# A change to a kernel

A Trainium2 kernel in Tile. Each change is traced through the code before it is run; then its result is given, and at the end why.

## The inputs

From the reference program:

~~~python
D_MODEL = 1024
BATCH = 1
SEQ = 1024
DEPTH = 1
DEC_BATCH = 8
DEC_SEQ = 1
PAST_LEN = 8192
PAGE_SIZE = 128
SB_HEADS = 8
SB_HEAD_DIM = 64
SB_WIDTH = SB_HEADS * SB_HEAD_DIM
SB_BLOCK = 128
SB_BIAS_INIT = -8.0
GLA_HEADS = 4
GLA_HEAD_K = 64
GLA_HEAD_V = 128
GLA_K_WIDTH = GLA_HEADS * GLA_HEAD_K
GLA_V_WIDTH = GLA_HEADS * GLA_HEAD_V
GLA_GATE_RANK = 16
GLA_TAU = 16.0
GLA_CHUNK = 64
D_FF = 4 * D_MODEL
ALPHA = (2.0 * DEPTH) ** 0.25
BETA = (8.0 * DEPTH) ** -0.25
LN_EPS = 1e-5
GN_EPS = 1e-6
IN_SPLITS = (SB_WIDTH, SB_WIDTH, SB_WIDTH, GLA_K_WIDTH, GLA_K_WIDTH, GLA_V_WIDTH, GLA_V_WIDTH,
             GLA_GATE_RANK, D_MODEL, D_MODEL)
N_IN = 3 * SB_WIDTH + 2 * GLA_K_WIDTH + 2 * GLA_V_WIDTH + GLA_GATE_RANK + 2 * D_MODEL
kernel_name = "stickbreak_gla_deepnorm_adaln_step"
_first_inputs = setup_inputs
_narrow_inputs = setup_inputs
~~~

The reference program's inputs, by name, type and shape:

~~~text
x_prompt: float32 [1, 1024, 1024]
x_sample: float32 [8, 1, 1024]
cache_k: float32 [1, 640, 128, 8, 64]
cache_v: float32 [1, 640, 128, 8, 64]
state_gla: float32 [1, 8, 4, 64, 128]
page_table: int32 [8, 64]
c_prompt: float32 [1, 1024]
c_sample: float32 [8, 1024]
w_ada: float32 [1, 1024, 6144]
b_ada: float32 [1, 6144]
w_in: float32 [1, 1024, 5136]
sb_bias: float32 [1, 8]
w_gla_g2: float32 [1, 16, 256]
b_gla_g: float32 [1, 256]
gla_norm_g: float32 [1, 128]
w_up_a: float32 [1, 512, 1024]
w_up_b: float32 [1, 512, 1024]
w_o: float32 [1, 1024, 1024]
ln1_g: float32 [1, 1024]
ln1_b: float32 [1, 1024]
w_ff1: float32 [1, 1024, 4096]
w_ff2: float32 [1, 4096, 1024]
ln2_g: float32 [1, 1024]
ln2_b: float32 [1, 1024]
~~~

## The kernel

This version passes the check below. Parts that the changes do not touch are left out, as marked.

~~~python
import heapq
from contextlib import ExitStack
import numpy as np
import concourse.bass as bass
import concourse.tile as tile
from concourse import mybir
from concourse._compat import with_exitstack
F32 = mybir.dt.float32
F32R = mybir.dt.float32r
I32 = mybir.dt.int32
U8 = mybir.dt.uint8
AF = mybir.ActivationFunctionType
ALU = mybir.AluOpType
AX = mybir.AxisListType
PSUM = bass.MemoryType.PSUM
P = 128
# ... lines 17 to 21 left out
ALPHA = 2.0 ** 0.25
LN_EPS = 1e-5
GN_EPS = 1e-6
C_Q, C_K, C_V = 0, 512, 1024
# ... lines 26 to 34 stand in the diff
    def spawn(self, gen, lag=0.0):
        heapq.heappush(self.q, (self.t + lag, self.n, gen, None))
        self.n += 1
    def one(self):
        due, n, gen, cond = heapq.heappop(self.q)
        self.t = max(self.t, due)
        if cond is not None and not cond():
            heapq.heappush(self.q, (self.t + 0.5, n, gen, cond))
            return
        w = next(gen, "end")
        if w != "end":
            lag, cond = (0.0, w) if callable(w) else (w or 0.0, None)
            heapq.heappush(self.q, (self.t + lag, n, gen, cond))
    def due(self, budget=1.5):
        until = self.t + budget
        polled = 0
# ... lines 51 to 73 stand in the diff
            self.one()
@with_exitstack
def tile_trunk_step(ctx: ExitStack, tc: tile.TileContext, i: dict, o: dict):
    nc = tc.nc
    V, S, G, E = nc.vector, nc.scalar, nc.gpsimd, nc.tensor
    cp = ctx.enter_context(tc.tile_pool(name="cp", bufs=1))
    sb = ctx.enter_context(tc.tile_pool(name="sb", bufs=1))
    ps = ctx.enter_context(tc.tile_pool(name="ps", bufs=1, space=PSUM))
# ... lines 82 to 88 stand in the diff
        return sb.tile([P, 512], F32R, tag="b1", name=name, bufs=16)
    def b2(name):
        return sb.tile([P, 512], F32R, tag="b2", name=name, bufs=16)
    def small(shape, name, dt=F32):
        return sb.tile(list(shape), dt, tag="small", name=name, bufs=5)
    def lns(shape, name):
        return sb.tile(list(shape), F32, tag="lns", name=name, bufs=10)
    def raw(shape, name):
        return sb.tile(list(shape), F32, tag="raw", name=name, bufs=N_RAW)
    def kvt(shape, name):
        return sb.tile(list(shape), F32, tag="kv", name=name, bufs=N_KV)
    def dk(shape, name):
        return sb.tile(list(shape), F32, tag="dk", name=name, bufs=4)
    def p_mm(shape=(P, 512), name="pmm"):
        return ps.tile(list(shape), F32, tag="mm", name=name, bufs=2)
    def p_z(shape=(P, 512), name="pz"):
        return ps.tile(list(shape), F32, tag="z", name=name, bufs=2)
    def p_big(x, shape=(P, 512), name="pbig"):
        return (p_mm, p_z)[x % 2](shape, name)
    def p_tr(shape=(P, 512), name="ptr"):
        return ps.tile(list(shape), F32, tag="tr", name=name, bufs=2)
    flow = Flow()
    def mm(out, lhsT, rhs, start, stop, **kw):
        n = 1
        for x in out.shape[1:]:
            n *= x
        passes, m = (1, 128) if lhsT.dtype == F32R else (4, max(32, out.shape[0]))
        flow.t += max(0.03, n * passes / 2400.0 * (m / 128.0 if m < 128 else 1.0))
        return E.matmul(out, lhsT, rhs, start=start, stop=stop, **kw)
# ... lines 118 to 122 left out
    w_ada, w_in = i["w_ada"][0], i["w_in"][0]
    w_up = (i["w_up_a"][0], i["w_up_b"][0])
# ... lines 125 to 137 left out
    d_gv = [[tc.dram_tile([512, 256], F32, name=f"d_gv{n}{c}") for c in range(2)] for n in range(2)]
    d_o = [[[tc.dram_tile([P, 512], F32, name=f"d_o{x}{k}{n}") for n in range(2)] for k in range(4)] for x in range(2)]
# ... lines 140 to 144 left out
    ident = cp.tile([P, P], F32, name="ident")
    G.memset(ident, 0.0)
    G.affine_select(ident, ident, [[-1, P]], ALU.not_equal, 1.0, base=0, channel_multiplier=1)
    sel = cp.tile([P, 8], F32, name="sel")
# ... lines 149 to 173 left out
    gmask = cp.tile([P, 4, P], U8, name="gmask")
    V.tensor_copy(gmask, gm_f[:, None, :].to_broadcast([P, 4, P]))
    hm_f = hk([P, 512], "hm_f")
    V.memset(hm_f, 0.0)
    for q in range(4):
        V.tensor_copy(
            hm_f[32 * q : 32 * q + 8].rearrange("p (h d) -> p h d", d=64),
            ident[0:8, 0:8, None].to_broadcast([8, 8, 64]),
# ... lines 182 to 190 stand in the diff
    nc.scalar.dma_start(bias_b, i["sb_bias"][0].partition_broadcast(P))
    nbias_b = cp.tile([P, HS], F32, name="nbias_b")
    V.tensor_scalar(nbias_b, bias_b, -1.0, None, ALU.mult)
    bias_c = cp.tile([P, 2], F32, name="bias_c")
    for h in range(HS):
        nc.scalar.dma_start(bias_c[16 * h : 16 * h + 16, 0:1], i["sb_bias"][0, h : h + 1].partition_broadcast(16))
    V.tensor_scalar(bias_c[:, 1:2], bias_c[:, 0:1], -1.0, None, ALU.mult)
    gnorm = cp.tile([P, 1], F32, name="gnorm")
# ... lines 199 to 206 stand in the diff
            idx[32 * g : 32 * g + 32].rearrange("p (b j) -> p b j", b=NB),
            i["page_table"].rearrange("b (j a) -> a b j", a=4)[g].partition_broadcast(32),
        )
    pid = cp.tile([P, 1], I32, name="pid")
# ... lines 211 to 213 left out
    V.tensor_tensor(idx, idx, pid.to_broadcast([P, NB * 16]), ALU.add)
    def ln_stats(xs, n):
# ... lines 216 to 228 left out
    def split(src, hi, lo, eng=None):
        S.activation(hi, src, AF.Copy)
        (eng or G).tensor_tensor(lo, src, hi.bitcast(F32), ALU.subtract)
    def load_split(src_ap, a, b, name):
        r = raw([P, a, b], name)
        nc.sync.dma_start(r, src_ap)
        h = sb.tile([P, a, b], F32R, tag="whi", name=name + "h", bufs=N_W)
        lo = sb.tile([P, a, b], F32R, tag="wlo", name=name + "l", bufs=N_W)
        split(r, h, lo)
        return r, h, lo
    def w_cols(w, c0, n):
        return w[:, c0 : c0 + n].rearrange("(k p) c -> p k c", p=P)
# ... lines 241 to 250 left out
    done = set()
# ... lines 252 to 260 left out
    def ada(g):
        for j in range(4):
            c0 = 2048 * g + 512 * j
            nc.scalar.dma_start(ada_acc[32 * j : 32 * j + 32], i["b_ada"][0, c0 : c0 + 512].partition_broadcast(32))
        pa = p_mm(name="pa") if g == 0 else None
        for k in range(8):
            r = kvt([P, 2048], "ra")
            nc.sync.dma_start(r, w_ada[P * k : P * k + P, 2048 * g : 2048 * g + 2048])
            if g:
                yield ADA_LAG
                pa = p_tr(name="pa")
# ... lines 272 to 291 left out
        if g in (1, 2):
            j0 = 0 if g == 1 else 2
            for j in range(2):
                jj = j0 + j
# ... lines 296 to 303 stand in the diff
        for k in range(8):
            pt = p_tr([P, 4, P], "pT")
            for t in range(4):
                turn(pt[:, t, :], xts[t][k // 4][:, P * (k % 4) : P * (k % 4) + P], ident)
            evac(k, pt.rearrange("p a b -> p (a b)"))
    def sample_T(xs, scale, shift, dst):
        pt = p_tr([P, 8, 8], "psT")
        for k in range(8):
            turn(pt[:, k, :], xs[k // 4][0:8, P * (k % 4) : P * (k % 4) + P], ident[0:8, 0:8])
        t = small([P, 2, 4, 8], "tsT")
# ... lines 314 to 323 left out
            xw = sb.tile([P, D], F32, tag=("whi", "wlo")[t % 2], name="xw", bufs=N_W)
# ... lines 325 to 332 left out
    xst = raw([8, D], "xst")
    nc.scalar.dma_start(xst, x_s)
    xsn = [hk([8, 512], f"xsn{h}") for h in range(2)]
    normed(xsn, (xst[:, 0:512], xst[:, 512:1024]), 8)
    for _ in ada0:
        pass
    sample_T(xsn, ada_smp("sc1"), ada_smp("sh1"), hsT)
    for n in range(2):
        for k in range(8):
            t = xnT[n][k]
# ... lines 343 to 350 stand in the diff
        for k in range(8):
            mm(p[:m], w[0][:, k, c], hhi[k][n], start=k == 0, stop=False)
            mm(p[:m], w[1][:, k, c], hhi[k][n], start=False, stop=False)
            mm(p[:m], w[0][:, k, c], hlo[k][n], start=False, stop=k == 7)
            if k % 2 and k < 7:
                yield
        return p[:m]
    def smp(r, n, slot, nat=None):
        pp = p_tr([P, P], "psm")
        for kk in range(2):
            for j in range(4):
                k = 4 * kk + j
                mm(pp[32 * j : 32 * j + 32, :n], hsT[:, k, :], r[:, k, :n], start=kk == 0, stop=kk == 1)
        part = small([P, P], "part")
        S.activation(part[:, :n], pp[:, :n], AF.Copy)
        def rest():
            if slot is not None:
                p2 = p_tr([P, 8], "ps2")
                mm(p2[:n, 0:8], part[:, :n], sel, start=True, stop=True)
                S.activation(sT[:n, slot, :], p2[:n, 0:8], AF.Copy)
                done.add(("sT", slot))
            if nat is not None:
                p3 = p_tr([8, P], "ps3")
                mm(p3[:, :n], sel, part[:, :n], start=True, stop=True)
                nat(p3[:, :n])
            yield 0.0
        flow.spawn(rest(), SLAG)
    def nat_proj(c0, out, scr, nat, slot=None):
        def sums(part, cc):
            p3 = p_tr([8, 256], "ps3n")
            mm(p3, sel, part, start=True, stop=True)
            V.tensor_copy(nat[:, 256 * cc : 256 * cc + 256], p3)
            if slot is not None:
                p2 = p_tr([P, 2, 8], "pgv")
                for c in range(2):
                    mm(p2[:, c, :], part[:, P * c : P * c + P], sel, start=True, stop=True)
                V.tensor_copy(sT[:, slot + 2 * cc : slot + 2 * cc + 2, :], p2)
            done.add(("nats", c0, cc))
            yield 0.0
        for cc in range(2):
            c1 = c0 + 256 * cc
            ws = []
            pn = p_tr([P, 256], "pns")
            for kk in range(2):
                r, h, lo = load_split(
                    w_in[512 * kk : 512 * kk + 512, c1 : c1 + 256].rearrange("(k p) c -> p k c", p=P), 4, 256, "wn"
                )
                for k in range(4):
                    mm(pn[32 * k : 32 * k + 32], hsT[:, 4 * kk + k, :], r[:, k, :], start=kk == 0, stop=kk == 1)
                ws.append((h, lo))
            part = hk([P, 256], "partn")
            S.activation(part, pn, AF.Copy)
            flow.spawn(sums(part, cc), SLAG)
            for t in range(8):
                n, c = t // 4, slice(P * (t % 4), P * (t % 4) + P)
                p = p_big(t, [P, 256])
                for k in range(8):
                    h, lo = ws[k // 4]
                    mm(p, hhi[k][n][:, c], h[:, k % 4, :], start=k == 0, stop=False)
                    mm(p, hhi[k][n][:, c], lo[:, k % 4, :], start=False, stop=False)
                    mm(p, hlo[k][n][:, c], h[:, k % 4, :], start=False, stop=k == 7)
                    if k == 3:
                        yield
                vt = hk([P, 256], "vnat")
                S.activation(vt, p, AF.Copy)
                if out is not None:
                    nc.scalar.dma_start(out[P * t : P * t + P, 256 * cc : 256 * cc + 256], vt)
                nc.scalar.dma_start(scr[n][cc][P * (t % 4) : P * (t % 4) + P, :], vt)
                yield
            done.add(("nat", c0, cc))
    for c in range(4):
        r = raw([P, 8, P], "wq")
        nc.sync.dma_start(r, w_cols(w_in, C_Q + P * c, P))
        def to_q(p, c=c):
            S.activation(q_nat[:, P * c : P * c + P], p, AF.Copy)
            done.add(("q", c))
        smp(r, P, None, to_q)
    osT = cp.tile([P, 4, 32], F32, name="osT")
    V.memset(osT, 0.0)
    def gather(src, b, j, name):
        t = kvt([P, 2048], name)
        G.indirect_dma_start(t, None, src, bass.IndirectOffsetOnAxis(ap=idx[:, 16 * b + j : 16 * b + j + 1], axis=0))
        return t
# ... lines 434 to 452 stand in the diff
        for r in range(4):
            turn(pt[:, r, :], z[:, r].rearrange("p h j -> p (h j)"), ident)
        sg = dk([P, 512], "sgd")
        kp = dk([P, 513], "kpd")
        V.memset(kp[:, 512:513], 1.0)
        for dst, bcol, sc in ((sg, 0, 0.125), (kp, 1, -0.125)):
            S.activation(
                dst[:, 0:512].rearrange("c (p r) -> c r p", r=4), pt, AF.Sigmoid,
                bias=bias_c[:, bcol : bcol + 1], scale=sc,
            )
        V.tensor_tensor_scan(
            kp[:, 0:512][:, ::-1], kp[:, 0:512][:, ::-1], zcol.to_broadcast([P, 512]), 1.0, ALU.mult, ALU.max
        )
        yield 7.0
# ... lines 467 to 480 stand in the diff
        yield 6.0
        wT = dk([P, 4, 16, 8], "wT")
        pt = p_tr([P, 4, P], "pwT")
        for r in range(4):
            turn(pt[:, r, :], sg.rearrange("c (p r) -> c r p", r=4)[:, r, :], ident)
        S.activation(wT.rearrange("p r j h -> p r h j"), pt.rearrange("p r (h j) -> p r h j", h=8), AF.Copy)
        done.add(("kp", b))
        flow.spawn(v_task(b, wT), 1.0)
    def v_task(b, wT):
# ... lines 490 to 512 left out
        po = p_tr([P, 4], "posT")
# ... lines 514 to 520 left out
        rg = slice(64 * h2, 64 * h2 + 64)
# ... lines 522 to 524 left out
        for s0 in range(512 * ((n - 1) // 512), -1, -512):
# ... lines 526 to 546 left out
        ws = {}
        for nm, c0 in (("q", C_Q), ("k", C_K)):
# ... lines 549 to 594 left out
    def attn_back(hp, t, h2, ats, vp, ob, need):
        for ent in ats.values():
            sg, _, w = ent
# ... lines 598 to 606 left out
        po = p_z([P, P], "po")
        rg = slice(64 * h2, 64 * h2 + 64)
# ... lines 609 to 617 left out
    def log_sig(dst, x, b, tmp):
        S.activation(tmp, x, AF.Abs, bias=b)
        S.activation(tmp, tmp, AF.Exp, scale=-1.0)
        S.activation(tmp, tmp, AF.Ln, bias=1.0)
        V.tensor_scalar(dst, x, b, 0.0, ALU.add, ALU.min)
        V.tensor_tensor(dst, dst, tmp, ALU.subtract)
    def rms_gate(o_ap, gate, dst, n):
        sq = hk([P, 512], "sq")
        S.activation(sq[:, :n], o_ap, AF.Square)
        yield 3.0
        pm = p_tr()
        mm(pm[:, :n], ones, sq[:, :n], start=True, stop=True)
        S.activation(sq[:, :n], pm[:, :n], AF.Sqrt, bias=eps_gn, scale=1.0 / P)
# ... lines 631 to 644 stand in the diff
        hl = small([P, 8, 16], "wglh", F32R)
# ... lines 646 to 699 stand in the diff
        ki, ke, eb = (fa([P, 512], x) for x in ("ki", "ke", "eb"))
        S.activation(eb, b, AF.Exp, scale=1.0 / 16)
        S.activation(ki, b, AF.Exp, scale=-1.0 / 16)
        b3 = b.rearrange("p (c x) -> p c x", x=64)
        V.tensor_tensor(
# ... lines 705 to 714 stand in the diff
            turn(pt[:, t, :], ke[:, P * t : P * t + P], ident)
        S.activation(ken, pt, AF.Copy)
        gv = [mid([P, 2, 256], f"gv{x}") for x in range(2)]
        for x in range(2):
            nc.sync.dma_start(gv[x], d_gv[n][hp][256 * x : 256 * x + 256, :].rearrange("(t p) c -> p t c", p=P))
        sa = [hk([P, 4, P], f"sa{x}") for x in range(2)]
        V.tensor_copy(sa[0][:, 0, :], s_car[hp])
        yield 4.0
        for half in range(2):
            pu = p_tr([P, 4, P], "pu")
            for cc in range(4):
# ... lines 726 to 733 left out
                V.scalar_tensor_tensor(
                    nxt, sa[c // 4][:, c % 4, :], eb[:, 64 * c + 63 : 64 * c + 64], pu[:, cc, :], ALU.mult, ALU.add
                )
            yield 2.0
        if n == 1:
            nc.scalar.dma_start(ns_p[2 * hp : 2 * hp + 2].rearrange("h k v -> (h k) v"), s_car[hp])
        yield 2.0
        for h2 in range(2):
            rg = slice(64 * h2, 64 * h2 + 64)
            pa = p_tr([P, 4, P], "patt")
# ... lines 744 to 759 stand in the diff
                    ci = 2 * t + x
                    mm(
# ... lines 762 to 778 stand in the diff
                    s0[hp][x], st0[4 * x : 4 * x + 4, 2 * hp : 2 * hp + 2].rearrange("b h k v -> (h k) b v")
                )
        gs = hk([P, 512], "gs")
# ... lines 782 to 785 left out
        ot = gs[:, 160:192].rearrange("p (a c b) -> p a c b", a=2, b=8)
        sr = gs[:, 192:224].rearrange("p (h b) -> p h b", b=8)
# ... lines 788 to 794 stand in the diff
        S.activation(inv, la, AF.Exp, scale=-1.0 / 16)
        V.scalar_tensor_tensor(qd, qT, 0.125, dec_, ALU.mult, ALU.mult)
        V.tensor_tensor(inv, inv, kT2, ALU.mult)
        V.tensor_tensor(inv, inv, qd, ALU.mult)
        for dst, src in ((qm, qd), (am, inv)):
            V.memset(dst, 0.0)
            for h2 in range(2):
                rg = slice(64 * h2, 64 * h2 + 64)
                V.tensor_copy(dst[rg, :, :, h2], src[rg])
        yield 5.0
        pa = p_tr([P, 32], "patts")
        mm(pa, ones, am.rearrange("p a b c -> p (a b c)"), start=True, stop=True)
        pi = p_z([P, 32], "pinter")
        for hp in range(2):
            for b in range(8):
                mm(pi[:, 16 * hp + 2 * b : 16 * hp + 2 * b + 2], s0[hp][b // 4][:, b % 4, :], qm[:, hp, b, :], start=True, stop=True)
        gvT = sT[:, SL_GV : SL_GV + 4, :].rearrange("p (a c) b -> p a c b", a=2)
        V.tensor_tensor(ot, pa.rearrange("p (a b c) -> p a c b", a=2, b=8), gvT, ALU.mult)
        V.tensor_tensor(ot, pi.rearrange("p (a b c) -> p a c b", a=2, b=8), ot, ALU.add)
        grT = sT[:, SL_GR : SL_GR + 4, :]
        S.activation(sr, grT, AF.Sigmoid)
        V.tensor_tensor(sr, sr, grT, ALU.mult)
# ... lines 817 to 822 stand in the diff
                pv = p_tr([P, P], "pvb")
                for h2 in range(2):
                    h = 2 * hp + h2
                    mm(
                        pv[64 * h2 : 64 * h2 + 64], ident[32:40, 32 + b : 33 + b].to_broadcast([8, 64]),
                        gv_nat[:, P * h : P * h + P], start=True, stop=True,
                    )
                V.tensor_scalar(s0[hp][b // 4][:, b % 4, :], s0[hp][b // 4][:, b % 4, :], dec_[:, hp, b : b + 1], None, ALU.mult)
                V.scalar_tensor_tensor(
                    s0[hp][b // 4][:, b % 4, :], pv, kT2[:, hp, b : b + 1], s0[hp][b // 4][:, b % 4, :], ALU.mult, ALU.add
                )
                yield 1.5
            for x in range(2):
                nc.scalar.dma_start(
                    ns_s[4 * x : 4 * x + 4, 2 * hp : 2 * hp + 2].rearrange("b h k v -> (h k) b v"), s0[hp][x]
# ... lines 838 to 857 stand in the diff
            t = alloc([P, 512], "row")
            nc.sync.dma_start(t, vec[512 * h : 512 * h + 512].partition_broadcast(P))
            out.append(t)
        return out
    def sub_ln(xs, n, g_t, b_t):
        normed(xs, xs, n)
        for h in range(2):
            G.tensor_tensor(xs[h][:n], xs[h][:n], g_t[h][:n], ALU.mult)
            G.tensor_tensor(xs[h][:n], xs[h][:n], b_t[h][:n], ALU.add)
    def halves(dram, n, name, alloc=hk):
        out = []
        for h in range(2):
            t = alloc([n, 512], name)
            nc.sync.dma_start(t, dram[:, 512 * h : 512 * h + 512])
            out.append(t)
        return out
    def sample_rows(*drams):
        t = kvt([8, 4, 512], "srow")
        for x, dram in enumerate(drams):
            nc.sync.dma_start(t[:, 2 * x : 2 * x + 2, :], dram.rearrange("b (h c) -> b h c", h=2))
        return [[t[:, 2 * x + h, :] for h in range(2)] for x in range(2)]
    def store(dram, xs, n):
        for h in range(2):
            nc.scalar.dma_start(dram[:, 512 * h : 512 * h + 512], xs[h][:n])
# ... lines 882 to 888 stand in the diff
                r = hk([P, 512], "or")
                nc.sync.dma_start(r, d_o[x][k][n])
# ... lines 891 to 913 stand in the diff
                acc.append(g)
                yield
            V.tensor_tensor(acc[0], acc[0], acc[1], ALU.add)
            h, lo = b2("mh"), b2("ml")
            split(acc[0], h, lo)
            mh.append((h, lo))
    def wo_tiles(cc):
        ws = []
        for kk in range(2):
            ws.append(load_split(
                w_o[512 * kk : 512 * kk + 512, 256 * cc : 256 * cc + 256].rearrange("(k p) c -> p k c", p=P),
                4, 256, "wo",
            ))
# ... lines 927 to 932 stand in the diff
            cs = slice(256 * (cc % 2), 256 * (cc % 2) + 256)
            hf = cc // 2
            ws = wo_tiles(cc)
            for t in range(4):
                c = slice(P * t, P * t + P)
                p = p_big(t, [P, 256])
                for k in range(8):
                    _, h, lo = ws[k // 4]
                    mm(p, mh[k][0][:, c], h[:, k % 4, :], start=k == 0, stop=False)
                    mm(p, mh[k][0][:, c], lo[:, k % 4, :], start=False, stop=False)
# ... lines 943 to 945 left out
                tmp = hk([P, 256], "tmp")
                V.tensor_tensor(tmp, gt_t[hf][:, cs], p, ALU.mult)
                V.scalar_tensor_tensor(xr[t][hf][:, cs], xr[t][hf][:, cs], ALPHA, tmp, ALU.mult, ALU.add)
# ... lines 949 to 952 left out
                    store(d_xn[4 * n + t], xr[t], P)
# ... lines 954 to 999 stand in the diff
        normed(xs, xs, 8)
        yield 12.0
        sample_T(xs, ada_smp("sc2"), ada_smp("sh2"), h2s)
        done.add("h2s")
    def second_in(n, h2, alloc):
        for hf in range(2):
            xs = []
            for t in range(4):
                x = hk([P, 512], "x1")
                nc.sync.dma_start(x, d_xn[4 * n + t][:, 512 * hf : 512 * hf + 512])
                xs.append(x)
            yield 9.0
            for kk in range(4):
# ... lines 1013 to 1020 left out
                h, lo = alloc("h2h"), alloc("h2l")
# ... lines 1022 to 1025 left out
    def ffn(n, h2, smpl):
# ... lines 1027 to 1032 left out
        def up_smp(u, part):
            p2 = p_tr([P, 8], "pfs2")
# ... lines 1035 to 1119 left out
        for t in range(4):
            xs = halves(d_x1[4 * n + t], P, "xf")
# ... lines 1122 to 1124 left out
        ws = yield from load_down(us)
        if smpl:
            part = hk([P, 512], "partf2")
            S.activation(part, pfs, AF.Copy)
            xs, gts = sample_rows(d_x1s, d_gate[1][1:9])
            yield 3.0
            for cc in range(2):
                p3 = p_tr([8, 512], "pfs3")
# ... lines 1133 to 1139 left out
        for t in range(4):
            tt = 512 * n + P * t
            for cc in range(2):
                p = down_tile(us, ws, t, cc)
                tmp = hk([P, 512], "tmpf")
                V.tensor_tensor(tmp, gt_t[cc], p, ALU.mult)
                V.tensor_tensor(f[t][cc], f[t][cc], tmp, ALU.add)
# ... lines 1147 to 1149 left out
            for h in range(2):
                S.activation(f[t][h], f[t][h], AF.Identity, bias=nm, scale=rs)
                G.tensor_tensor(f[t][h], f[t][h], g_t[h], ALU.mult)
# ... lines 1153 to 1175 stand in the diff
        yield from mix_up(1, mhb)
        flow.spawn(second_in(0, h2a, b1))
        yield from mix_out(1, mhb)
# ... lines 1179 to 1197 stand in the diff
    "ln1_g", "ln1_b", "w_ff1", "w_ff2", "ln2_g", "ln2_b",
]
# ... lines 1200 to 1227 left out
~~~

## The check

Each version is built for the chip and then run in the instruction-level simulator with its race detector on. The run must end, and the outputs must be finite and agree with the reference within bounds. A version can fail by a data race, a semaphore race, a deadlock, NaN or inf, wrong values, a read of memory that it has not written, or a refusal by the build. The simulator fills memory that was never written with NaN and refuses most reads of bytes that still belong to an earlier tile. Tile gives a tile its slot at its first write; tiles of one tag take their slots in the order in which the code first writes them, while other ready work may be reordered; a deadlock over slots is found when the kernel is built.

## Change 1, to the kernel above

~~~diff
--- before.py
+++ after.py
@@ -26,9 +26,9 @@
 C_GQ, C_GK, C_GV, C_GR, C_GL = 1536, 1792, 2048, 2560, 3072
 C_BA, C_BB = 3088, 4112
 ADA_LAG, SLAG = 16.0, 3.0
-K_PACE, V_LAG = 8.5, 9.0
+K_PACE, K_LAG, V_LAG = 8.5, 4.0, 9.0
 A_LAG, A_PACE, B_LAG, SG_MAX = 8.0, 2.0, 3.0, 5
-N_HK, N_RAW, N_W, N_KV = 9, 3, 3, 3
+N_HK, N_MID, N_RAW, N_W, N_KV = 8, 10, 3, 3, 3
 class Flow:
     def __init__(self):
         self.t, self.q, self.n = 0.0, [], 0
@@ -51,23 +51,35 @@
         while self.q and self.q[0][0] <= min(self.t, until) and polled < 40:
             polled += 1
             self.one()
-    def until(self, cond, fill):
-        idle, end = 0, None
-        if not callable(cond):
-            end = self.t + cond
-        while (self.t < end) if end is not None else (not cond()):
-            if next(fill, "end") != "end":
-                self.due()
-            elif end is not None and (not self.q or self.q[0][0] >= end):
-                self.t = end
+    def run(self, streams):
+        wait = [None] * len(streams)
+        idle = 0
+        def ready(x):
+            w = wait[x]
+            return w is None or (w() if callable(w) else self.t >= w)
+        while streams:
+            for x in range(len(streams)):
+                if ready(x):
+                    break
             else:
+                times = [w for w in wait if w is not None and not callable(w)]
+                if times and (not self.q or self.q[0][0] > min(times)):
+                    self.t = max(self.t, min(times))
+                    continue
                 idle += 1
                 assert self.q and idle < 100000, "nothing left that could go on"
                 self.one()
-    def run(self, heavy, fill=iter(())):
-        for w in heavy:
-            if w is not None:
-                self.until(w, fill)
+                continue
+            idle = 0
+            wait[x] = None
+            w = next(streams[x], "end")
+            while w is None:
+                self.due()
+                w = next(streams[x], "end")
+            if w == "end":
+                del streams[x], wait[x]
+            else:
+                wait[x] = w if callable(w) else self.t + w
             self.due()
     def drain(self):
         while self.q:
@@ -82,7 +94,7 @@
     def hk(shape, name, dt=F32):
         return sb.tile(list(shape), dt, tag="hk", name=name, bufs=N_HK)
     def mid(shape, name, dt=F32):
-        return sb.tile(list(shape), dt, tag="mid", name=name, bufs=8)
+        return sb.tile(list(shape), dt, tag="mid", name=name, bufs=N_MID)
     def fa(shape, name, dt=F32):
         return sb.tile(list(shape), dt, tag="fa", name=name, bufs=8)
     def b1(name):
@@ -182,9 +194,11 @@
         )
     hmask = cp.tile([P, 512], U8, name="hmask")
     V.tensor_copy(hmask, hm_f)
-    seg0 = cp.tile([1, 8, 16], F32, name="seg0")
+    nat = cp.tile([P, 512], F32, name="nat")
+    q_nat, gv_nat, v_nat = nat[0:8], nat[32:40], nat[64:72]
+    seg0, seg1 = (nat[96:97, P * x : P * x + P].rearrange("o (h j) -> o h j", h=8) for x in range(2))
+    crow = nat[96:97, 256:384]
     V.memset(seg0, 0.0)
-    seg1 = cp.tile([1, 8, 16], F32, name="seg1")
     V.memset(seg1, 0.0)
     V.memset(seg1[:, :, 15:16], 1.0)
     bias_b = cp.tile([P, HS], F32, name="bias_b")
@@ -199,8 +213,9 @@
     nc.scalar.dma_start(gnorm, i["gla_norm_g"].rearrange("o (p u) -> (o p) u", u=1))
     bgla = cp.tile([P, 2], F32, name="bgla")
     nc.scalar.dma_start(bgla, i["b_gla_g"].rearrange("o (c p) -> (o p) c", p=P))
-    wg2 = cp.tile([16, 256], F32, name="wg2")
-    nc.scalar.dma_start(wg2, i["w_gla_g2"][0])
+    wg2 = cp.tile([P, 256], F32, name="wg2")
+    for q in range(4):
+        nc.scalar.dma_start(wg2[32 * q : 32 * q + 16], i["w_gla_g2"][0])
     idx = cp.tile([P, NB * 16], I32, name="idx")
     for g in range(4):
         G.dma_start(
@@ -296,8 +311,8 @@
                 nc.scalar.dma_start(d_gate[g - 1][:, 512 * j : 512 * j + 512], adn[32 * jj : 32 * jj + 9])
         done.add(f"ada{g}")
         yield 0.0
-    hhi = [[b1(f"hhi{k}_{n}") for n in range(2)] for k in range(8)]
-    hlo = [[b2(f"hlo{k}_{n}") for n in range(2)] for k in range(8)]
+    hhi = [[(b1, b2)[n](f"hhi{k}_{n}") for n in range(2)] for k in range(8)]
+    hlo = [[(b1, b2)[n](f"hlo{k}_{n}") for n in range(2)] for k in range(8)]
     hsT = cp.tile([P, 8, 32], F32, name="hsT")
     V.memset(hsT, 0.0)
     def transposed(xts, evac):
@@ -343,8 +358,6 @@
             V.tensor_scalar(t, t, ada_col("sc1", k), ada_col("sh1", k), ALU.mult, ALU.add)
             split(t, hhi[k][n], hlo[k][n], V if n == 0 or k % 2 else G)
     sT = cp.tile([P, 41, 8], F32, name="sT")
-    nat = cp.tile([P, 512], F32, name="nat")
-    q_nat, gv_nat, v_nat = nat[0:8], nat[32:40], nat[64:72]
     def proj_T(w, c, n):
         p = p_mm()
         m = c.stop - c.start
@@ -434,19 +447,23 @@
     def k_task():
         yield lambda: all(("q", c) in done for c in range(4))
         for b in range(NB):
-            if b > 1:
-                yield lambda: ("kp", b - 2) in done
+            if b:
+                yield lambda: ("kd", b - 1) in done and (b == 1 or ("kp", b - 2) in done)
             z = dk([P, 4, 8, 16], "z")
             qb = ps.tile([P, 512], F32, tag="qb", name="qb", bufs=1)
             mm(qb, ident[0:8, b : b + 1].to_broadcast([8, P]), q_nat, start=True, stop=True)
             for j in range(16):
                 kt = gather(ck, b, j, "kt")
-                k3 = kt.rearrange("p (r c) -> p r c", c=512)
-                V.tensor_tensor(k3, k3, qb[:, None, :].to_broadcast([P, 4, 512]), ALU.mult)
-                V.tensor_reduce(z[:, :, :, j], kt.rearrange("p (r h d) -> p r h d", r=4, h=8), AX.X, ALU.add)
+                flow.spawn(k_dot(j, z, qb, kt), K_LAG)
                 yield K_PACE if b else 0.6 * K_PACE
-            flow.spawn(k_post(b, z), 8.0)
+            flow.spawn(k_post(b, z), K_LAG + 6.0)
+    def k_dot(j, z, qb, kt):
+        k3 = kt.rearrange("p (r c) -> p r c", c=512)
+        V.tensor_tensor(k3, k3, qb[:, None, :].to_broadcast([P, 4, 512]), ALU.mult)
+        V.tensor_reduce(z[:, :, :, j], kt.rearrange("p (r h d) -> p r h d", r=4, h=8), AX.X, ALU.add)
+        yield 0.0
     def k_post(b, z):
+        done.add(("kd", b))
         if b > 1:
             yield lambda: ("v", b - 2) in done
         pt = p_tr([P, 4, P], "pzT")
@@ -467,14 +484,13 @@
         pr = p_tr([1, 8, 16], "prow")
         mm(pr.rearrange("o h j -> o (h j)"), kp[:, 0:1], ident, start=True, stop=True)
         V.tensor_copy(seg0[:, :, 0:15], pr[:, :, 1:16])
-        row = sb.tile([1, P], F32, tag="row", name="crow", bufs=1)
         V.tensor_tensor_scan(
-            row[:, ::-1], seg0.rearrange("o h j -> o (h j)")[:, ::-1],
+            crow[:, ::-1], seg0.rearrange("o h j -> o (h j)")[:, ::-1],
             seg1.rearrange("o h j -> o (h j)")[:, ::-1], 1.0, ALU.mult, ALU.max,
         )
         yield 5.0
         pc = p_tr([P, 1], "pcol")
-        mm(pc, row, ident[0:1, 0:1], start=True, stop=True)
+        mm(pc, crow, ident[96:97, 96:97], start=True, stop=True)
         col = sb.tile([P, 1], F32, tag="col", name="ccol", bufs=2)
         S.activation(col, pc, AF.Copy)
         V.scalar_tensor_tensor(sg, sg, col, kp[:, 1:513], ALU.mult, ALU.mult)
@@ -631,14 +647,13 @@
         V.reciprocal(sq[:, :n], sq[:, :n])
         V.tensor_tensor(sq[:, :n], sq[:, :n], o_ap, ALU.mult)
         V.scalar_tensor_tensor(dst, sq[:, :n], gnorm, gate, ALU.mult, ALU.mult)
-    gmt = [cp.tile([P, 4, P], F32, name=f"gmt{x}") for x in range(2)]
-    for x in range(2):
-        V.memset(gmt[x], 0.0)
+    gmt = cp.tile([P, 4, P], F32, name="gmt")
+    V.memset(gmt, 0.0)
     ogs = cp.tile([P, 4, 32], F32, name="ogs")
     V.memset(ogs, 0.0)
     SL_GQ, SL_GK, SL_GV, SL_GR, SL_GL, SL_BA, SL_BB = 12, 14, 16, 20, 24, 25, 33
     s_car = [cp.tile([P, P], F32, name=f"s_car{hp}") for hp in range(2)]
-    glive = [0, 0]
+    glT = cp.tile([P, 256], F32, name="glT")
     def gla():
         rl = small([P, 8, 16], "wgl")
         nc.sync.dma_start(rl, w_cols(w_in, C_GL, 16))
@@ -646,54 +661,57 @@
         ll = small([P, 8, 16], "wgll", F32R)
         split(rl, hl, ll)
         smp(rl, 16, SL_GL)
-        glT = []
         for n in range(2):
             p = yield from proj_T((hl, ll), slice(0, 16), n)
-            g = mid([16, 512], f"glT{n}")
-            S.activation(g, p, AF.Copy)
-            glT.append(g)
+            for x in range(2):
+                q = 2 * n + x
+                S.activation(glT[32 * q : 32 * q + 16], p[:, 256 * x : 256 * x + 256], AF.Copy)
             yield
         for hp in range(2):
-            dcy = [None, None]
-            for n in range(2):
-                flow.spawn(gla_decay(hp, n, glT, dcy), 3.0)
-            srs = []
-            if hp:
-                yield lambda: ("core", 0, 1) in done
-            for h2 in range(2):
-                wr = load_split(w_cols(w_in, C_GR + P * (2 * hp + h2), P), 8, P, "wgr")
-                smp(wr[0], P, SL_GR + 2 * hp + h2)
-                for n in range(2):
+            V.memset(s_car[hp], 0.0)
+        before = None
+        for n in range(2):
+            for hp in range(2):
+                if before is not None:
+                    yield lambda before=before: ("core",) + before in done
+                before = (hp, n)
+                dcy = []
+                flow.spawn(gla_decay(hp, n, dcy), 3.0)
+                srs = []
+                for h2 in range(2):
+                    wr = load_split(w_cols(w_in, C_GR + P * (2 * hp + h2), P), 8, P, "wgr")
+                    if n == 0:
+                        smp(wr[0], P, SL_GR + 2 * hp + h2)
                     p = yield from proj_T(wr[1:], slice(0, P), n)
                     sr = mid([P, 512], f"sr{n}")
                     S.activation(sr, p, AF.Sigmoid)
                     V.tensor_tensor(sr, sr, p, ALU.mult)
                     srs.append(sr)
                     yield
-            yield lambda: None not in dcy
-            wq = load_split(w_cols(w_in, C_GQ + P * hp, P), 8, P, "wgq")
-            smp(wq[0], P, SL_GQ + hp)
-            wk = load_split(w_cols(w_in, C_GK + P * hp, P), 8, P, "wgk")
-            smp(wk[0], P, SL_GK + hp)
-            V.memset(s_car[hp], 0.0)
-            for n in range(2):
-                ki, ke, eb = dcy[n]
+                wq = load_split(w_cols(w_in, C_GQ + P * hp, P), 8, P, "wgq")
+                if n == 0:
+                    smp(wq[0], P, SL_GQ + hp)
+                yield lambda: len(dcy) > 0
+                ki, ke, eb = dcy
                 qd = fa([P, 512], "qd")
                 p = yield from proj_T(wq[1:], slice(0, P), n)
                 V.scalar_tensor_tensor(qd, p, 0.125, eb, ALU.mult, ALU.mult)
                 yield
+                wk = load_split(w_cols(w_in, C_GK + P * hp, P), 8, P, "wgk")
+                if n == 0:
+                    smp(wk[0], P, SL_GK + hp)
                 p = yield from proj_T(wk[1:], slice(0, P), n)
                 V.tensor_tensor(ki, ki, p, ALU.mult)
                 V.tensor_tensor(ke, ke, p, ALU.mult)
-                yield
                 flow.spawn(gla_core(hp, n, qd, ki, ke, eb, srs), 4.0)
-    def gla_decay(hp, n, glT, dcy):
-        yield lambda: glive[0] < 2
-        glive[0] += 1
+    def gla_decay(hp, n, dcy):
         b, tmp = hk([P, 512], "b"), hk([P, 512], "gtmp")
-        p = p_tr()
-        mm(p, wg2[:, P * hp : P * hp + P], glT[n], start=True, stop=True)
-        log_sig(tmp, p, bgla[:, hp : hp + 1], b)
+        for x in range(2):
+            cs = slice(256 * x, 256 * x + 256)
+            q = slice(32 * (2 * n + x), 32 * (2 * n + x) + 16)
+            p = p_tr([P, 256])
+            mm(p, wg2[q, P * hp : P * hp + P], glT[q], start=True, stop=True)
+            log_sig(tmp[:, cs], p, bgla[:, hp : hp + 1], b[:, cs])
         for c in range(8):
             cs = slice(64 * c, 64 * c + 64)
             V.tensor_tensor_scan(b[:, cs], ones[:, 0:64], tmp[:, cs], 0.0, ALU.mult, ALU.add)
@@ -705,10 +723,9 @@
             ke.rearrange("p (c x) -> p c x", x=64), b3[:, :, 63:64].to_broadcast([P, 8, 64]), b3, ALU.subtract
         )
         S.activation(ke, ke, AF.Exp, scale=1.0 / 16)
-        dcy[n] = (ki, ke, eb)
+        dcy += [ki, ke, eb]
+        yield 0.0
     def gla_core(hp, n, qd, ki, ke, eb, srs):
-        yield lambda: glive[1] == 0
-        glive[1] = 1
         ken = hk([P, 4, P], "ken")
         pt = p_tr([P, 4, P], "pke")
         for t in range(4):
@@ -744,16 +761,13 @@
             for t in range(4):
                 c = slice(P * t, P * t + P)
                 mm(pa[:, t, :], ki[rg, c], qd[rg, c], start=True, stop=True)
-            V.copy_predicated(gmt[h2], gmask, pa)
-            yield 1.5
-        yield 3.0
-        for h2 in range(2):
-            rg = slice(64 * h2, 64 * h2 + 64)
+            V.copy_predicated(gmt, gmask, pa)
+            yield 4.0
             po = p_z([P, 512], "pgo")
             for t in range(4):
                 oc = po[:, P * t : P * t + P]
                 mm(
-                    oc, gv[t // 2][:, t % 2, P * h2 : P * h2 + P], gmt[h2][:, t, :], start=t == 0, stop=False,
+                    oc, gv[t // 2][:, t % 2, P * h2 : P * h2 + P], gmt[:, t, :], start=t == 0, stop=False,
                     skip_group_check=True,
                 )
                 for x in range(2):
@@ -762,17 +776,20 @@
                         oc[:, 64 * x : 64 * x + 64], sa[ci // 4][rg, ci % 4, :], qd[rg, 64 * ci : 64 * ci + 64],
                         start=False, stop=t == 3 and x == 1, skip_group_check=True,
                     )
-            og = hk([P, 512], "og")
-            if h2:
-                glive[1] = 0
-            yield from rms_gate(po, srs[2 * h2 + n], og, 512)
-            nc.scalar.dma_start(d_o[1][2 * hp + h2][n], og)
-            yield 1.0
-        glive[0] -= 1
-        done.add(("core", hp, n))
+            flow.spawn(gla_out(hp, n, h2, po, srs[h2]), 3.0)
+            yield 3.0
+    def gla_out(hp, n, h2, po, sr):
+        og = hk([P, 512], "og")
+        yield from rms_gate(po, sr, og, 512)
+        nc.scalar.dma_start(d_o[1][2 * hp + h2][n], og)
+        if h2:
+            done.add(("core", hp, n))
     def gla_sample():
+        yield lambda: all(("sT", x) in done for x in range(SL_GQ, SL_BA) if not SL_GV <= x < SL_GV + 4)
+        yield lambda: all(("nats", C_GV, x) in done for x in range(2))
         qT, kT2 = sT[:, SL_GQ : SL_GQ + 2, :], sT[:, SL_GK : SL_GK + 2, :]
-        s0 = [[dk([P, 4, P], f"s0_{hp}{x}") for x in range(2)] for hp in range(2)]
+        s0t = kvt([P, 2, 2, 4, P], "s0")
+        s0 = [[s0t[:, hp, x] for x in range(2)] for hp in range(2)]
         for hp in range(2):
             for x in range(2):
                 nc.sync.dma_start(
@@ -788,7 +805,7 @@
         og = gs[:, 224:256]
         for hp in range(2):
             p = p_tr([P, 8], "plas")
-            mm(p, wg2[:, P * hp : P * hp + P], sT[0:16, SL_GL, :], start=True, stop=True)
+            mm(p, wg2[0:16, P * hp : P * hp + P], sT[0:16, SL_GL, :], start=True, stop=True)
             log_sig(la[:, hp], p, bgla[:, hp : hp + 1], tm[:, hp])
         yield 6.0
         S.activation(dec_, la, AF.Exp, scale=1.0 / 16)
@@ -817,6 +834,7 @@
         yield 2.0
         yield from rms_gate(ot.rearrange("p a c b -> p (a c b)"), sr.rearrange("p h b -> p (h b)"), og, 32)
         V.tensor_copy(ogs[:, :, 0:8], og.rearrange("p (h b) -> p h b", b=8))
+        done.add("ogs")
         yield 3.0
         for hp in range(2):
             for b in range(8):
@@ -838,20 +856,27 @@
                 )
             yield 3.0
     def branch_gates():
-        for x, (c0, slot) in enumerate(((C_BA, SL_BA), (C_BB, SL_BB))):
-            for m in range(8):
-                w = load_split(w_cols(w_in, c0 + P * m, P), 8, P, "wbr")
-                smp(w[0], P, slot + m)
-                for n in range(2):
-                    p = yield from proj_T(w[1:], slice(0, P), n)
+        blocks = [(x, m) for x in range(2) for m in range(8)]
+        while blocks:
+            some = blocks[: 3 if len(blocks) == 3 else 1]
+            del blocks[: len(some)]
+            ws = []
+            for n in range(2):
+                for y, (x, m) in enumerate(some):
+                    if n == 0:
+                        ws.append(load_split(w_cols(w_in, (C_BA, C_BB)[x] + P * m, P), 8, P, "wbr"))
+                        smp(ws[y][0], P, (SL_BA, SL_BB)[x] + m)
+                    p = yield from proj_T(ws[y][1:], slice(0, P), n)
                     g = hk([P, 512], "brg")
                     S.activation(g, p, AF.Sigmoid)
                     nc.scalar.dma_start(d_br[x][m][n], g)
-                    yield
-        done.add("gates")
+                    yield 0.0
+                if not blocks:
+                    done.add(("gates", n))
     def sample_gates():
         yield lambda: all(("sT", SL_BA + m) in done for m in range(16))
         S.activation(sT[:, SL_BA : SL_BA + 16, :], sT[:, SL_BA : SL_BA + 16, :], AF.Sigmoid)
+        done.add("gates_s")
     def rows(vec, alloc=hk):
         out = []
         for h in range(2):
@@ -882,7 +907,7 @@
     ms, h2s = hsT, cT
     def mix_up(n, mh):
         yield lambda: all(("attn", hp, 4 * n + t) in done for hp in range(4) for t in range(4))
-        yield lambda: ("core", 0, n) in done and ("core", 1, n) in done
+        yield lambda: ("core", 0, n) in done and ("core", 1, n) in done and ("gates", n) in done
         ohl = []
         for x in range(2):
             for k in range(4):
@@ -891,23 +916,24 @@
                 h, lo = b1("oh"), b1("ol")
                 split(r, h, lo, V)
                 ohl.append((h, lo))
-        yield 8.0
+        yield 9.0
         for m in range(8):
             acc = []
+            r = raw([P, 2, 4, P], "ru")
+            wh = sb.tile([P, 2, 4, P], F32R, tag="whi", name="wuh", bufs=N_W)
+            wl = sb.tile([P, 2, 4, P], F32R, tag="wlo", name="wul", bufs=N_W)
             for x in range(2):
-                r = raw([P, 4, P], "ru")
-                nc.sync.dma_start(r, w_up[x][:, P * m : P * m + P].rearrange("(k p) c -> p k c", p=P))
-                wh = sb.tile([P, 4, P], F32R, tag="whi", name="wuh", bufs=N_W)
-                wl = sb.tile([P, 4, P], F32R, tag="wlo", name="wul", bufs=N_W)
-                split(r, wh, wl)
+                nc.sync.dma_start(r[:, x], w_up[x][:, P * m : P * m + P].rearrange("(k p) c -> p k c", p=P))
+            split(r, wh, wl)
+            for x in range(2):
                 g = hk([P, 512], "g")
                 nc.sync.dma_start(g, d_br[x][m][n])
-                p = p_mm()
+                p = p_big(x)
                 for k in range(4):
                     h, lo = ohl[4 * x + k]
-                    mm(p, wh[:, k, :], h, start=k == 0, stop=False)
-                    mm(p, wl[:, k, :], h, start=False, stop=False)
-                    mm(p, wh[:, k, :], lo, start=False, stop=k == 3)
+                    mm(p, wh[:, x, k, :], h, start=k == 0, stop=False)
+                    mm(p, wl[:, x, k, :], h, start=False, stop=False)
+                    mm(p, wh[:, x, k, :], lo, start=False, stop=k == 3)
                     if k == 1:
                         yield
                 V.tensor_tensor(g, g, p, ALU.mult)
@@ -927,6 +953,8 @@
         return ws
     def mix_out(n, mh):
         yield lambda: "ada1" in done and "ada2" in done and ("core", 1, 1) in done
+        yield lambda: all(("attn", hp, 7) in done for hp in range(4))
+        yield 3.0
         gt_t, g_t, b_t = rows(d_gate[0][0], fa), rows(i["ln1_g"][0], fa), rows(i["ln1_b"][0], fa)
         xr = [halves(x_p[512 * n + P * t : 512 * n + P * t + P], P, "xr", mid) for t in range(4)]
         for cc in range(4):
@@ -954,46 +982,58 @@
                 yield
     def mix_sample():
         V.memset(h2s, 0.0)
-        for m in range(8):
-            for x in range(2):
-                r = raw([P, 4, P], "ru")
-                nc.sync.dma_start(r, w_up[x][:, P * m : P * m + P].rearrange("(k p) c -> p k c", p=P))
-                pp = p_tr([P, P], "pups")
+        got = []
+        def up_sum(x, m0, part):
+            p2 = p_tr([P, 2, 8], "pups2")
+            for c in range(2):
+                mm(p2[:, c, :], part[:, P * c : P * c + P], sel, start=True, stop=True)
+            sl = (SL_BA, SL_BB)[x] + m0
+            V.tensor_tensor(sT[:, sl : sl + 2, :], sT[:, sl : sl + 2, :], p2, ALU.mult)
+            got.append(0)
+            yield 0.0
+        for x in (1, 0):
+            if x == 0:
+                yield lambda: "decode" in done
+            for m0 in range(0, 8, 2):
+                r = raw([P, 4, 256], "rus")
+                nc.sync.dma_start(r, w_up[x][:, P * m0 : P * m0 + 256].rearrange("(k p) c -> p k c", p=P))
+                yield 4.0
+                pp = p_tr([P, 256], "pups")
                 src = (osT, ogs)[x]
                 for k in range(4):
                     mm(pp[32 * k : 32 * k + 32], src[:, k, :], r[:, k, :], start=True, stop=True)
-                part = small([P, P], "partu")
+                part = hk([P, 256], "partu")
                 S.activation(part, pp, AF.Copy)
-                yield SLAG
-                p2 = p_tr([P, 8], "pups2")
-                mm(p2, part, sel, start=True, stop=True)
-                gate = sT[:, (SL_BA, SL_BB)[x] + m, :]
-                if x == 0:
-                    V.tensor_tensor(ms[:, m, 0:8], gate, p2, ALU.mult)
-                else:
-                    V.tensor_tensor(gate, gate, p2, ALU.mult)
-                    V.tensor_tensor(ms[:, m, 0:8], ms[:, m, 0:8], gate, ALU.add)
-                yield 1.0
+                flow.spawn(up_sum(x, m0, part), SLAG)
+        yield lambda: len(got) == 8
+        V.tensor_tensor(ms[:, :, 0:8], sT[:, SL_BA : SL_BA + 8, :], sT[:, SL_BB : SL_BB + 8, :], ALU.add)
         xs, gts = sample_rows(x_s, d_gate[0][1:9])
-        for cc in range(4):
+        def out_sum(cc, part):
             cs = slice(256 * (cc % 2), 256 * (cc % 2) + 256)
             hf = cc // 2
-            pn = p_tr([P, 256], "pos")
+            p3 = p_tr([8, 256], "pos2")
+            mm(p3, sel, part, start=True, stop=True)
+            V.tensor_tensor(gts[hf][:, cs], gts[hf][:, cs], p3, ALU.mult)
+            V.scalar_tensor_tensor(xs[hf][:, cs], xs[hf][:, cs], ALPHA, gts[hf][:, cs], ALU.mult, ALU.add)
+            got.append(0)
+            yield 0.0
+        for cc in range(4):
+            rr = []
             for kk in range(2):
                 r = raw([P, 4, 256], "wos")
                 nc.sync.dma_start(
                     r, w_o[512 * kk : 512 * kk + 512, 256 * cc : 256 * cc + 256].rearrange("(k p) c -> p k c", p=P)
                 )
+                rr.append(r)
+            yield 5.0
+            pn = p_tr([P, 256], "pos")
+            for kk in range(2):
                 for k in range(4):
-                    mm(pn[32 * k : 32 * k + 32], ms[:, 4 * kk + k, :], r[:, k, :], start=kk == 0, stop=kk == 1)
+                    mm(pn[32 * k : 32 * k + 32], ms[:, 4 * kk + k, :], rr[kk][:, k, :], start=kk == 0, stop=kk == 1)
             part = hk([P, 256], "parto")
-            V.tensor_copy(part, pn)
-            yield SLAG
-            p3 = p_tr([8, 256], "pos2")
-            mm(p3, sel, part, start=True, stop=True)
-            V.tensor_tensor(gts[hf][:, cs], gts[hf][:, cs], p3, ALU.mult)
-            V.scalar_tensor_tensor(xs[hf][:, cs], xs[hf][:, cs], ALPHA, gts[hf][:, cs], ALU.mult, ALU.add)
-            yield 1.0
+            S.activation(part, pn, AF.Copy)
+            flow.spawn(out_sum(cc, part), SLAG)
+        yield lambda: len(got) == 12
         g_t, b_t = sample_rows(i["ln1_g"][0].partition_broadcast(8), i["ln1_b"][0].partition_broadcast(8))
         sub_ln(xs, 8, g_t, b_t)
         store(d_x1s, xs, 8)
@@ -1153,23 +1193,13 @@
                 G.tensor_tensor(f[t][h], f[t][h], b_t[h], ALU.add)
             store(y_p[tt : tt + P], f[t], P)
             yield
-    gates = branch_gates()
-    def samples():
-        yield lambda: "decode" in done
-        yield from gla_sample()
-        yield from mix_sample()
     h2a, h2b = [], []
-    def program():
+    def main():
         yield from nat_proj(C_V, nv_p, d_v, v_nat)
-        flow.spawn(v_smp())
         for hp in range(4):
             if hp:
                 yield lambda: ("attn", hp - 1, 7) in done and ("k_out", hp - 1) in done
             yield from attn_proj(hp)
-        yield from nat_proj(C_GV, None, d_gv, gv_nat, SL_GV)
-        yield lambda: ("attn", 3, 7) in done and ("k_out", 3) in done
-        yield from gla()
-        yield from gates
         mha, mhb = [], []
         yield from mix_up(0, mha)
         yield from mix_out(0, mha)
@@ -1179,19 +1209,27 @@
         flow.spawn(second_in(1, h2b, b2), 60.0)
         yield from ffn(0, h2a, False)
         yield from ffn(1, h2b, True)
+    def second():
+        yield from nat_proj(C_GV, None, d_gv, gv_nat, SL_GV)
+        yield from gla()
     def v_smp():
         yield lambda: all(("nats", C_V, cc) in done for cc in range(2))
         nc.scalar.dma_start(nv_s, v_nat)
     def conditioning():
         for g in (1, 2):
             yield from ada(g)
+    def samples():
+        yield from gla_sample()
+        yield lambda: ("core", 1, 1) in done and "gates_s" in done
+        yield from mix_sample()
     flow.spawn(k_task())
     flow.spawn(conditioning(), 20.0)
     flow.spawn(sample_gates(), 50.0)
     flow.spawn(samples(), 100.0)
-    flow.run(program(), gates)
+    flow.spawn(v_smp(), 20.0)
+    flow.run([main(), second(), branch_gates()])
     flow.drain()
-    print('flow', flow.t)
+    print("flow", flow.t)
 _INS = [
     "x_prompt", "x_sample", "cache_k", "cache_v", "state_gla", "page_table", "c_prompt", "c_sample",
     "w_ada", "b_ada", "w_in", "sb_bias", "w_gla_g2", "b_gla_g", "gla_norm_g", "w_up_a", "w_up_b", "w_o",
~~~

### Trace

1. Hunks in order.
- Constants: `K_LAG` new, `N_HK` 9 to 8, `N_MID` 10 (was 8).
- `Flow.run` interleaves several generators at trace time.
- `nat` is allocated earlier; `seg0`, `seg1` and `crow` become views of its partition 96.
- `wg2` becomes `[P, 256]`, loaded at partitions 0, 32, 64, 96.
- `hhi`/`hlo`: tag `b1` for n=0, `b2` for n=1.
- `k_task`: the dot moves to the spawned `k_dot`; new flag `("kd", b)`.
- `k_post`: `mm(pc, crow, ident[96:97, 96:97])`.
- One `gmt`; `glT` becomes a `cp` tile `[P, 256]`.
- `gla`: n outer, hp inner; `gla_decay` runs two 256-column matmuls; `gla_out` is new.
- `gla_sample`: `s0` moves from `dk` to `kv`.
- `branch_gates`, `mix_up`, `mix_out`, `mix_sample`: new waits, shapes, spawned sums.
- Three streams: `main`, `second`, `branch_gates`.

2. Does SBUF still fit? `mid` gains 2 × 2048 B, `hk` loses 2048 B. `glT` adds 1024 B, one `gmt` removes 2048 B, `seg0`, `seg1` and `row` remove 3 × 512 B. The net is 4096 − 2048 + 1024 − 2048 − 1536 = −512 B. `s0t` is 2·2·4·128·4 = 8192 B, equal to a `kv` slot of 2048 fp32. `ru` and `rus` are 4096 B, equal to `[P, 8, P]`. PSUM tags keep their `bufs`. Space shrinks.

3. Are the partition-96 operands legal? The scan reads `seg0` and `seg1` and writes `crow`, all starting at 96, so both SBUF inputs share quadrant 3. In `mm(pc, crow, ident[96:97, 96:97])` both operands start at 96 and `ident[96, 96]` is 1. The Trainium skill, "TensorE: Matmul & The Clock Gate", has the row tile follow the operands' start partition, at 0, 32, 64 or 96. Columns 0:128, 128:256 and 256:384 are disjoint; `seg0` and `seg1` are memset and `crow` is written by the scan before the matmul. The views are legal and written first.

4. Does `gla_decay` read written rows? q = 2n + x gives 0:16 and 32:48 for n=0, 64:80 and 96:112 for n=1. `wg2` is loaded on exactly those rows, and `glT[32*q : 32*q + 16]` receives tokens 256x onward of half n before any spawn. Each matmul gets its own `p_tr([P, 256])` tile, so the two row tiles write different banks. The added `yield 0.0` keeps the function a generator. Rows and tokens match.

5. Does `k_dot` precede its readers? Gather j spawns `k_dot` 4 later; the loop then yields 8.5 (5.1 for b=0), so dot j is due before gather j+1. `k_post` is due 10 after the last yield, so all 16 columns of `z` are traced before it. `qb` (1 slot) is rewritten only after `("kd", b - 1)`, which `k_post` sets after those dots.

The lambda closes over `b`, and `Flow.one` polls it while the generator is suspended, so `b` is current.

6. Does one `gmt` suffice? For h2=0, `copy_predicated` writes it, the `po` matmuls read it, and h2=1 writes after them. The next core starts only after `("core",) + before`, set in `gla_out` for h2=1. Unmasked elements keep the memset zero. Writes and reads alternate.

7. Tag `kv` has 3 slots, and `k_task` streams gathers through it. `s0t` is held from its loads to the `ns_s` stores; by data, those depend on Vector and TensorE work inside `gla_sample`, not on gathers. `sample_rows` runs after `"decode"`, holding `xs, gts` and `g_t, b_t`: 2 of 3. In the diff, `sample_rows(x_s, ...)` follows both x passes, so that order stands. The count fits.

8. The three-block round of `branch_gates`. Blocks go singly until 3 remain. At n=0 three `load_split` calls take all 3 slots of `whi` and `wlo`, and each is held until its n=1 `proj_T`. A `yield 0.0` follows every projection, and `run` then picks the first ready stream, so `main` or `second` may be traced here. If `second` traces `wr = load_split(...)` after two `wbr` loads, the count is 3; the third `wbr` then waits only for `wr`'s readers, traced earlier in the same uninterrupted segment. If it lands after all three, `wr` needs `wbr` 0's slot, released by n=1 matmuls traced later than `wr`'s own. Those need `mm` tiles, first written in trace order behind `wr`'s projection: a cycle. Whether this interleaving arises depends on `flow.t` and on `attn_proj`, whose lines are left out.

9. Tags `b1`, `b2`. `hhi[k][0]` and `hlo[k][0]` fill all 16 `b1` slots. `mix_up(0)` writes `oh`, `ol` into `b1` after `("core", 0, 0)`, `("core", 1, 0)`, `("gates", 0)` and attention tiles 0 to 3 of hp=3; the n=0 readers shown precede these. `mh`, `ml` go to `b2`, now filled by 16 n=1 tiles. Their readers include `gla`'s n=1 projections and the last gates. `mix_up(0)` does not wait for `("gates", 1)` or for `gla` reaching (1, 1).

10. Can `b2("mh")` be traced before those readers? `("gates", 0)` is set as the n=0 loop ends; `branch_gates` runs on to its first n=1 projection and yields 0.0 with two left. `main` has priority. If gates end last, `main` traces the `ohl` loads and yields 9.0. Each `proj_T` costs 24 × 512/2400 = 5.12 of its own, so two take at least 10.2: if the spawned tasks run in between add little, the second starts before 9 and completes. That likely closes the `b2` case for gates, and for step 8 the `ru` load then comes after those releases.

11. If `gla` ends later, `main` may start once `("core", 1, 0)` is set, while (0, 1) and (1, 1) remain: eight projections plus waits for decay and core. After `yield 9.0`, the m loop holds only bare `yield`, which `run` consumes without switching streams. All eight m trips would be traced before `second` resumes. `mh` for m=0 can then wait for later-traced readers of `b2`, while `acc[0]` holds an `hk` slot: 2 `g` tiles per m against 8 slots, with `ru`, `whi`, `wlo` and `mm` tiles ahead in tag order. `gla`'s `load_split` and `p_mm` queue behind them, a cycle. However `second` starts early, at `main`'s first wait (hp=1), and runs in every attention wait; whether it finishes before hp=3's attention rests on lines left out.

12. `mix_sample`: `ms` is `hsT`, overwritten after `"gates_s"`, `("core", 1, 1)` and `"decode"`; the q and k `smp` calls sit in unseen lines, with all of decode ahead of that write. `up_sum` slots 25 + m0 and 33 + m0 stay below 41. `mix_up` indexes `wh[:, x, k, :]` consistently, and `srs[h2]` matches the two entries per (hp, n).

13. Weighing. No printed line gives a fault certain on every schedule. The possible faults are slot cycles found at build: `b2` in step 11, then `whi`/`wlo` in step 8, with `hk` cut to 8 under three streams adding pressure. The `b2` cycle of step 11 needs `gla` to lag behind `main`; gates has the lowest priority and advances only when the streams ahead of it wait or have ended, and `yield 9.0` likely covers its tail. The riskiest new access, the partition-96 matmul on `crow`, is closed by `ident[96:97, 96:97]` sharing its start partition. The forecast is a pass, with a build-time deadlock as the main alternative.

Verdict before the run: it passes the check (chance of passing: 52 in 100).

### Result

The version passed the check.

## Why change 1 passed

A near version failed with a data race:

~~~text
PsumBankConflict: PSUM bank conflict (core 0): PE WRITE(ptr_2614) and the earlier PE WRITE(ptr_2614) both use PSUM bank 0, partitions 0-31, and nothing orders them: the earlier instruction is PE instruction #1300 and engine PE is only synchronized with PE instructions through #1281. PSUM collision: two Tensor Engine matmuls from different row tiles (stationary operands at SBUF partitions 0 and 32, tiling mode 32x128) write the same PSUM bank quadrant (partitions 0-127 and 0-127) without ordering. The PE array runs different row tiles of one tiling mode concurrently; on trn2 this is NRT error 1004 (PSUM_COLLISION) at 4 or more fp32 columns per matmul and silently wrong sums at 1-2 columns.
[cut]
~~~

From that version to this one:

~~~diff
--- before.py
+++ after.py
@@ -707,9 +707,10 @@
     def gla_decay(hp, n, dcy):
         b, tmp = hk([P, 512], "b"), hk([P, 512], "gtmp")
-        p = p_tr()
         for x in range(2):
+            cs = slice(256 * x, 256 * x + 256)
             q = slice(32 * (2 * n + x), 32 * (2 * n + x) + 16)
-            mm(p[:, 256 * x : 256 * x + 256], wg2[q, P * hp : P * hp + P], glT[q], start=True, stop=True)
-        log_sig(tmp, p, bgla[:, hp : hp + 1], b)
+            p = p_tr([P, 256])
+            mm(p, wg2[q, P * hp : P * hp + P], glT[q], start=True, stop=True)
+            log_sig(tmp[:, cs], p, bgla[:, hp : hp + 1], b[:, cs])
         for c in range(8):
             cs = slice(64 * c, 64 * c + 64)
~~~

The sharpest new access is in `gla_decay`. The change moves `wg2` and `glT` to partition groups, so `q = slice(32 * (2 * n + x), 32 * (2 * n + x) + 16)` starts at 0 and 32 for n=0, at 64 and 96 for n=1. The two matmuls of one call therefore run in different row tiles.

The deciding rule is in the Trainium skill, "PSUM — Partial Sum Buffer": different row tiles must not write one bank at the same time, and software has to synchronize them. The message states the same.

The near version took one `p = p_tr()` of 512 fp32 columns, one 2 KiB bank, and wrote `p[:, 256 * x : 256 * x + 256]` from both matmuls. The message names two writes to `ptr_2614` with stationary operands at partitions 0 and 32, matching `wg2[q]` for n=0. Disjoint columns do not help; it cites error 1004 at 4 or more columns, and these write 256.

Here `p = p_tr([P, 256])` stands inside the loop: two tiles of tag `tr`, each padded to a bank, and two live tiles never share a bank. The earlier kernel issued one matmul, with both operands at partition 0, so no pair existed. A chip run: not run.

The trace in hindsight. Step 4 decided it: "Each matmul gets its own `p_tr([P, 256])` tile, so the two row tiles write different banks." Step 13 ranked `crow` riskiest instead; the near version failed at step 4's line.

Step 5 holds: `K_LAG + 6.0` gives 10 after the last yield. Step 12 is false in one clause: it places the q `smp` call in unseen lines, but `smp(r, P, None, to_q)` is printed; a k call for attention is not.

Steps 8, 11 and 12 rested on left-out lines, among them `attn_proj`; step 10 on modelled `flow.t` costs. The build succeeded, so the cycles feared over `whi`/`wlo`, `b2` and `hk` did not arise in this trace order.

To carry over. When a change moves matmul operands to different 32-partition starts, check that neighbouring matmuls from different row tiles of one tiling mode do not write the same PSUM bank quadrant without ordering, for instance by giving them separate PSUM tiles; disjoint columns of one bank are not enough.
